# Two-layer adaptive-norm transformer trunk with differential and grouped-query attention

A Trainium2 kernel in raw Bass, and a series of changes to it. Each change is traced through the code, then its result is given.

The kernel gives each engine its own program in one block and orders them only with semaphores. The sync engine streams weight quarters into `raw` and modulation tiles into `ada_w`. ScalarE and VectorE split each weight block into a high and a low part, and TensorE adds three matmuls per contraction tile and token tile into the PSUM tensor `pair`. The two attention stages are software pipelines of 16 units: TensorE makes scores, transposes and value products, ScalarE takes exponentials and copies out of PSUM, and VectorE takes maxima, normalises and forms the low part. Pairs of full and free semaphores in `slots`, with counters such as `a_ready`, `oh_ready` and `h_ready`, say when a buffer may be read or overwritten.

## The inputs

The reference program's inputs, by name, type and shape:

~~~text
x: float32 [1, 256, 2048]
c: float32 [1, 2048]
w_ada: float32 [2, 2048, 12288]
b_ada: float32 [2, 12288]
ln_mix_g: float32 [2, 2048]
ln_mix_b: float32 [2, 2048]
ln_mlp_g: float32 [2, 2048]
ln_mlp_b: float32 [2, 2048]
w_up: float32 [2, 2048, 8192]
w_down: float32 [2, 8192, 2048]
a_w_qkv: float32 [1, 2048, 6144]
a_w_o: float32 [1, 2048, 2048]
a_lambda_q1: float32 [1, 128]
a_lambda_k1: float32 [1, 128]
a_lambda_q2: float32 [1, 128]
a_lambda_k2: float32 [1, 128]
a_subln_g: float32 [1, 256]
b_w_qkv: float32 [1, 2048, 2560]
b_b_qkv: float32 [1, 2560]
b_sinks: float32 [1, 32]
b_w_o: float32 [1, 2048, 2048]
b_b_o: float32 [1, 2048]
~~~

## The kernel

This version passes the check below. Parts that the changes do not touch are left out, as marked.

~~~python
import math
from contextlib import ExitStack
import numpy as np
import concourse.bass as bass
from concourse import mybir
F32 = mybir.dt.float32
F32R = mybir.dt.float32r
BF16 = mybir.dt.bfloat16
ALU = mybir.AluOpType
ACT = mybir.ActivationFunctionType
AX_X = mybir.AxisListType.X
ds = bass.ds
P = 128
D = 2048
S = 256
NT = S // P
DEPTH = 2
KT = D // P
NC = 512
NCH = D // NC
SUB = 8
SPLITS = 4
RAW = 4
DFF = 4 * D
QUARTERS = DFF // D
HA, DHA = 8, 128
HB, DHB, KVB = 32, 64, 4
THETA = 10000.0
EPS = 1e-5
ALPHA = (2 * DEPTH) ** 0.25
LAM_INIT = 0.8 - 0.6 * math.exp(-0.3 * 0)
SCALE_A = DHA ** -0.5
SCALE_B = DHB ** -0.5
ADA_W = 1024
ADA_SLOTS = 4
MASKED = -1e30
T0_B = 1 + 3 * 2 + 8 + 4 * QUARTERS
MOD = {(0, "a"): 0, (0, "m"): 2, (1, "a"): 4, (1, "m"): 6}
ADA_FAST = ([0, 1, 2, 3, 4, 5, 6, 7, 7], [0, 0, 1, 2, 2, 3, 4])
ADA_SLOW = ([0, 2, 4, 6], [0, 2, 4, 6], [0, 1, 2, 4, 6], [0, 2, 4])
class Count:
    def __init__(self):
        self.n, self.it, self.per = 0, None, 0
    def at(self, plus=0, times=1, over=1):
        v = ((self.n // over) + plus) * times
        if self.it is None:
            return v
        assert self.per % over == 0
        step = self.per // over * times
        return self.it * step + v if step else v
# ... lines 51 to 63 left out
    def counts(self):
        return dict(block=self.block, ada=self.ada, t0=self.t0, t1=self.t1, rope=self.rope, up=self.up)
# ... lines 66 to 75 left out
def trunk(nc, x_in, c_in, w_ada, b_ada, ln_mix_g, ln_mix_b, ln_mlp_g, ln_mlp_b, w_up, w_down,
          a_w_qkv, a_w_o, a_lambda_q1, a_lambda_k1, a_lambda_q2, a_lambda_k2, a_subln_g,
          b_w_qkv, b_b_qkv, b_sinks, b_w_o, b_b_o, ident_in, mask_in, rope_a_in, rope_b_in, out):
    with ExitStack() as ctx:
        place = [-(-nc.sbuf_base // 32) * 32]
        def sb(name, shape, dt=F32, at=None):
            if at is None:
                at = place[0]
                place[0] += -(-int(np.prod(shape[1:])) * 4 // 32) * 32
            return nc.alloc_sbuf_tensor_at(name, shape, dt, offset=at)
        def sem(name):
            return ctx.enter_context(nc.semaphore(name))
# ... lines 88 to 96 left out
        x = sb("x", [P, NT, D])
        y = sb("y", [P, NT, D])
        ada_w = sb("ada_w", [P, ADA_SLOTS, ADA_W])
        acc = sb("acc", [P, 2, ADA_W])
        gate = sb("gate", [P, D])
        bc = sb("bc", [P, 2, 2, NC])
        work = sb("work", [P, 3, NT, NC])
        ident = sb("ident", [P, P])
        ones = sb("ones", [P, P])
        mask32 = sb("mask32", [P, 2, P])
        mask = sb("mask", [P, 2, P], BF16)
        ident16 = sb("ident16", [P, P], BF16)
        rope_a = sb("rope_a", [P, NT, 3, DHA // 2])
        rope_b = sb("rope_b", [P, NT, 3, DHB // 2])
        cvec = sb("cvec", [P, P])
        lnvec = sb("lnvec", [P, 4, DEPTH, KT])
        bvec = sb("bvec", [P, DEPTH * 6 * KT])
        mod = sb("mod", [P, 8 * KT])
        s1 = sb("s1", [P, KT])
        s2 = sb("s2", [P, KT])
        stats = sb("stats", [P, NT, NCH, 6])
# ... lines 118 to 125 left out
        R, RR, SQ = work[:, 0], work[:, 1], work[:, 2]
# ... lines 127 to 131 left out
        def p_a(u):
            return R[:, u % 2].rearrange("p (h k) -> p h k", h=2)
        def a_a(u):
            return RR[:, 0, (u % 2) * 2 * P:(u % 2 + 1) * 2 * P]
        def at_a(u):
            return RR[:, 1, (u % 2) * 2 * P:(u % 2 + 1) * 2 * P]
        def on_(u):
            return SQ[:, 0, (u % 2) * 2 * P:(u % 2 + 1) * 2 * P]
        junk = SQ[:, 1, 0:2 * P]
        def p_b(u):
            return work[:, u % 2].rearrange("p t (h k) -> p (t h) k", h=2)
        pair = ctx.enter_context(nc.psum_tensor("pair", [P, 2, NT, NC], F32))
        turn = ctx.enter_context(nc.psum_tensor("turn", [P, 2, 2 * NC], F32))
        T = [turn[:, 0].rearrange("p (k s) -> p k s", s=S), turn[:, 1].rearrange("p (k s) -> p k s", s=S)]
# ... lines 146 to 189 left out
        def chunk(tile):
            return tile.rearrange("p t n -> p (t n)").rearrange("p (k s) -> p k s", s=S)
# ... lines 192 to 194 left out
        def span(start, n):
            return slice(start, start + n) if isinstance(start, int) else ds(start, n)
        def w_rows(w, row, col):
            return w[span(row, 4 * P), span(col, NC)].rearrange("(k p) n -> p k n", p=P)
        def ada_src(layer, part, half, kt):
            col = part * D + half * ADA_W
            return w_ada[layer, kt * P:(kt + 1) * P, span(col, ADA_W)]
        block = ctx.enter_context(nc.Block())
        @block.sync
        def _(sp):
            st = State()
            def load_ada(src):
                a = st.ada
                wait(sp, ada_added, a.at(1))
                sp.dma_start(ada_w[:, a.n % ADA_SLOTS], src).then_inc(ada_arrived[a.n % ADA_SLOTS], 16)
                a.n += 1
            def load_block(src, ada=(), ada_of=None):
                b = st.block
                for q in range(RAW):
                    sp.wait_ge(lo_ready, b.at(0, SUB) + 2 * q + 2)
                    sp.dma_start(raw[:, q], src(q)).then_inc(raw_arrived[q], 16)
                    for n in ada:
                        if n // 2 == q:
                            load_ada(ada_of())
                b.n += 1
            def half_stream(layer, part, half):
                k = iter(range(KT))
                return lambda: ada_src(layer, part, half, next(k))
            sp.dma_start(ident[:], ident_in).then_inc(loads, 16)
            sp.dma_start(mask32[:], mask_in.rearrange("p (a k) -> p a k", a=2)).then_inc(loads, 16)
            sp.dma_start(rope_a[:], rope_a_in.rearrange("(t p) c f -> p t c f", p=P)).then_inc(loads, 16)
            sp.dma_start(rope_b[:], rope_b_in.rearrange("(t p) c f -> p t c f", p=P)).then_inc(loads, 16)
            for i, v in enumerate((a_lambda_q1, a_lambda_k1, a_lambda_q2, a_lambda_k2)):
                sp.dma_start(SQ[:, 0, i * P:(i + 1) * P], v[0].partition_broadcast(P)).then_inc(loads, 16)
            sp.dma_start(sink[:], b_sinks[0].partition_broadcast(P)).then_inc(loads, 16)
            sp.wait_ge(cleared, 1)
            sp.dma_start(R[0:KT, 0, 0:P], c_in.rearrange("o (k p) -> (o k) p", p=P)).then_inc(vec_in, 16)
            sp.dma_start(R[32:34, 0, 0:P], a_subln_g.rearrange("o (k p) -> (o k) p", p=P)).then_inc(vec_in, 16)
            for i, v in enumerate((ln_mix_g, ln_mix_b, ln_mlp_g, ln_mlp_b)):
                sp.dma_start(R[32 * i:32 * i + 32, 0, P:2 * P],
                             v.rearrange("l (k p) -> (l k) p", p=P)).then_inc(vec_in, 16)
            for l in range(DEPTH):
                sp.dma_start(R[0:96, 0, (2 + l) * P:(3 + l) * P],
                             b_ada[l:l + 1].rearrange("o (k p) -> (o k) p", p=P)).then_inc(vec_in, 16)
            sp.dma_start(x[:], x_in.rearrange("o (t p) d -> p (o t) d", p=P)).then_inc(x_loaded, 16)
            with sp.Fori(0, 2) as it:
                st.loop(it, dict(ada=2 * KT))
                for half in range(2):
# ... lines 243 to 245 left out
            def qkv_a(col):
                return lambda q: w_rows(a_w_qkv[0], q * 4 * P, col)
# ... lines 248 to 297 left out
            for j in range(NCH):
                sp.wait_ge(x_affine, 3 * NCH + j + 1)
                sp.dma_start(out_v[:, :, j * NC:(j + 1) * NC], x[:, :, j * NC:(j + 1) * NC]).then_inc(stored, 16)
            sp.wait_ge(stored, 16 * NCH)
        @block.scalar
        def _(act):
# ... lines 304 to 310 left out
            def block_done(b):
                act.wait_ge(used, (b + 1) * SUB + SPLITS)
            def block_(before=None, later=None, n0=0, n1=SUB, hooks=None):
                for n in range(n0, n1):
                    split_hi(n)
                    if before and n == 1:
                        before(st.block.at(-1), (st.block.n - 1) % 2)
                    if later and n == later[0]:
                        later[1]()
                    if hooks and n in hooks:
                        hooks[n]()
                if n1 == SUB:
                    st.block.n += 1
# ... lines 324 to 352 left out
            def load_bc(slot, *rows):
                wait(act, bc_free[slot], st.bc[slot])
                for i, (row, n) in enumerate(rows):
                    dst = bc[:, slot].rearrange("p a n -> p (a n)")[:, NC * i:NC * i + n]
                    act.dma_start(dst, row.partition_broadcast(P)).then_inc(bc_arrived[slot], 16)
                st.bc[slot] += 1
# ... lines 359 to 365 left out
            def norm(site):
                def xn(j):
                    if site == 0:
                        return
                    for t in range(NT):
                        act.activation(x[:, t, j * NC:(j + 1) * NC], x[:, t, j * NC:(j + 1) * NC], ACT.Identity,
                                       bias=nmr[:, t:t + 1], scale=rstd[:, t:t + 1]).then_inc(xn_ready, 1)
                def hi(j):
                    t = (st.t0, st.t1)[j % 2]
                    act.wait_ge(t_free[j % 2], t.at(1))
                    t.n += 1
                    act.activation(h_hi[:, 4 * j:4 * j + 4], chunk(work[:, 1 + j % 2]),
                                   ACT.Copy).then_inc(h_hi_ready, 1)
                if site:
                    act.wait_ge(nmr_ready, site)
                if site == 4:
                    for j in range(NCH):
                        xn(j)
                    return
                xn(0)
                xn(1)
                xn(2)
                hi(0)
                xn(3)
                for j in (1, 2, 3):
                    hi(j)
# ... lines 392 to 415 left out
            def attention_a():
                units = [(j, qt) for j in range(HA) for qt in range(NT)]
                def exps(u):
                    j, qt = units[u]
                    nk = (qt + 1) * P
                    full, free = slots[f"s{u % 2}"]
                    act.wait_ge(nb_ready, u + 1)
                    wait(act, a_ready, u - 1)
                    for h in range(2):
                        last = act.activation(p_a(u)[:, h, 0:nk], pair[:, u % 2, 0, h * 2 * P:h * 2 * P + nk],
                                              ACT.Exp, bias=small[:, u % 2, 1, h:h + 1], scale=SCALE_A,
                                              accum_out=small[:, u % 2, 2, h:h + 1])
                    last.then_inc(free, 1)
                def turned(u):
                    j, qt = units[u]
                    n = (qt + 1) * P
                    full, free = slots[f"a{u % 2}"]
                    act.wait_ge(full, u // 2 + 1)
                    if u >= 2:
                        act.wait_ge(slots["pv"][0], u - 1)
                    act.activation(at_a(u)[:, 0:n], turn[:, 0, (u % 2) * NC:(u % 2) * NC + n],
                                   ACT.Copy).then_inc(free, 1)
                def square(u):
                    act.wait_ge(slots["pv"][0], u + 1)
                    wait(act, ssq_ready, u)
                    wait(act, orstd_ready, u - 1)
                    act.activation(junk, turn[:, 1, 0:2 * P], ACT.Square, scale=1 / 16,
                                   accum_out=small[:, u % 2, 4, 0:1]).then_inc(ssq_ready, 1)
                def hi(u):
                    j, qt = units[u]
                    act.wait_ge(slots["ot"][0], u + 1)
                    for e in range(2):
                        last = act.activation(h_hi[:, 2 * j + e, qt * P:(qt + 1) * P],
                                              turn[:, 1, NC + e * P:NC + (e + 1) * P], ACT.Copy,
                                              scale=gsub[:, e:e + 1])
                    last.then_inc(oh_ready, 1)
                for i in range(len(units) + 5):
                    if 0 <= i - 5 < len(units):
                        hi(i - 5)
                    if i < len(units):
                        exps(i)
                    if 0 <= i - 2 < len(units):
                        turned(i - 2)
                    if 0 <= i - 3 < len(units):
                        square(i - 3)
            block_(n1=SPLITS)
            attention_a()
            block_(n0=SPLITS)
            for j in range(1, NCH):
                block_()
            def mlp(layer, site):
                st.t1.n += (6, 2)[layer]
                block_(n1=SPLITS)
                norm(site)
                load_affine(0)()
                load_affine(1)()
                block_(n0=SPLITS, hooks={5: load_affine(2), 6: load_affine(3)})
                per = dict(block=8, t0=4, up=4)
                with act.Fori(0, QUARTERS - 1) as it:
# ... lines 475 to 491 left out
            def load_qkv_bias(j):
                return lambda: load_bc(0, (b_b_qkv[0, j * NC:(j + 1) * NC], NC))
# ... lines 494 to 504 left out
            def attention_b():
                units = [(g, qt) for g in range(HB // 4) for qt in range(NT)]
                def exps(u):
                    g, qt = units[u]
                    nk = (qt + 1) * P
                    full, free = slots[f"s{u % 2}"]
                    act.wait_ge(nb_ready, 2 * HA + u + 1)
                    if u >= 2:
                        act.wait_ge(slots["a0"][0], HA + u - 1)
                        act.wait_ge(den_ready, u - 1)
                    for h in range(4):
                        act.activation(p_b(u)[:, h, 0:nk],
                                       pair[:, u % 2].rearrange("p t (h k) -> p (t h) k", h=2)[:, h, 0:nk],
                                       ACT.Exp, bias=small[:, u % 2, 1, h:h + 1], scale=SCALE_B,
                                       accum_out=small[:, u % 2, 2, h:h + 1])
                    act.activation(small[:, u % 2, 4], small[:, u % 2, 3], ACT.Exp,
                                   scale=SCALE_B).then_inc(free, 1)
                def turned(u):
                    g, qt = units[u]
                    full, free = slots["a0"]
                    act.wait_ge(full, HA + u + 1)
                    if u >= 2:
                        act.wait_ge(slots["pv"][0], 2 * HA + u - 1)
                    act.activation(et_b[u % 2][:, :, 0:(qt + 1) * P],
                                   turn[:, 0].rearrange("p (h k) -> p h k", h=4)[:, :, 0:(qt + 1) * P],
                                   ACT.Copy).then_inc(free, 1)
                def hi(u):
                    g, qt = units[u]
                    act.wait_ge(slots["ot"][0], 2 * HA + u + 1)
                    act.activation(h_hi[:, 2 * g:2 * g + 2, qt * P:(qt + 1) * P],
                                   turn[:, 1, NC:NC + 2 * P].rearrange("p (e q) -> p e q", e=2),
                                   ACT.Copy).then_inc(oh_ready, 1)
                for i in range(len(units) + 4):
                    if 0 <= i - 4 < len(units):
                        hi(i - 4)
                    if i < len(units):
                        exps(i)
                    if 0 <= i - 1 < len(units):
                        turned(i - 1)
            attention_b()
            st.t1.n += 2
            load_bc(0, (b_b_o[0, 0:2 * NC], 2 * NC))
            load_bc(1, (b_b_o[0, 2 * NC:4 * NC], 2 * NC))
            block_(n0=SPLITS)
            for j in range(1, NCH):
                block_()
            ln_rows["now"] = (ln_mix_g[1], ln_mix_b[1])
            mlp(1, 3)
            ln_rows["now"] = (ln_mlp_g[1], ln_mlp_b[1])
# ... lines 554 to 559 left out
        def _(dve):
            st = State()
            def link(ins):
                st.steps += 1
                ins.then_inc(step, 1)
                dve.wait_ge(step, st.steps)
# ... lines 566 to 589 left out
            def gate_out(half, slot=None):
                def run():
                    sl = half if slot is None else slot
                    bc_wait(sl, 1)
                    dve.wait_ge(t_full[1], st.t1.at(1))
                    dve.scalar_tensor_tensor(gate[:, half * ADA_W:(half + 1) * ADA_W], turn[:, 1], 1.0,
                                             bc[:, sl].rearrange("p a n -> p (a n)"),
                                             ALU.add, ALU.add).then_inc(t_free[1], 1)
                    st.t1.n += 1
                    dve.wait_ge(t_free[1], st.t1.at())
                    dve.sem_inc(bc_free[sl], 1)
                return run
# ... lines 602 to 604 left out
            def block_done(b):
                dve.wait_ge(used, (b + 1) * SUB + SPLITS)
            def block_(before=None, later=None, n0=0, n1=SUB, ada=(), hooks=None):
                for n in range(n0, n1):
                    split_lo(n)
                    if before and n == 1:
                        before(st.block.at(-1), (st.block.n - 1) % 2)
                    if later and n == 4:
                        later()
                    for m in ada:
                        if m == n:
                            ada_tile()
                    if hooks and n in hooks:
                        hooks[n]()
                if n1 == SUB:
                    st.block.n += 1
            def over_t(row):
                return row.unsqueeze(1).broadcast_to([P, NT, NC])
# ... lines 623 to 642 left out
            def down_last(j):
                def run(b, pp):
                    down_add(j)(b, pp)
                    dve.wait_ge(evacuated, b + 3)
                    link(dve.tensor_tensor(cols(y, j), cols(y, j), over_t(gate[:, j * NC:(j + 1) * NC]), ALU.mult))
                    dve.wait_ge(x_affine, st.affine)
                    residual(j)
                return run
# ... lines 651 to 658 left out
            def out_b(j):
                def run(b, pp):
# ... lines 661 to 668 left out
                    link(dve.tensor_tensor(cols(y, j), cols(y, j), over_t(gate[:, j * NC:(j + 1) * NC]), ALU.mult))
                    dve.wait_ge(x_affine, st.affine)
                    residual(j)
                return run
# ... lines 673 to 680 left out
            def norm(site, layer=0, g=0):
# ... lines 682 to 701 left out
                def u(j):
# ... lines 703 to 711 left out
                    t.n += 1
                def lo(j):
                    dve.wait_ge(h_hi_ready, 4 * site + j + 1)
                    dve.tensor_tensor(h_lo[:, 4 * j:4 * j + 4], chunk(work[:, 1 + j % 2]),
                                      h_hi[:, 4 * j:4 * j + 4].bitcast(F32), ALU.subtract).then_inc(h_ready, 1)
# ... lines 717 to 724 left out
                st.h += 4
            def affine(site, j):
                def run():
                    bc_wait(j % 2, 2)
                    dve.wait_ge(xn_ready, 8 * (site - 1) + 2 * j + 2)
                    link(dve.tensor_tensor(cols(x, j), cols(x, j), over_t(bc[:, j % 2, 0]), ALU.mult))
                    dve.tensor_tensor(cols(x, j), cols(x, j), over_t(bc[:, j % 2, 1]), ALU.add).then_inc(x_affine, 1)
                    st.affine += 1
                    dve.wait_ge(x_affine, st.affine)
                    dve.sem_inc(bc_free[j % 2], 1)
                return run
            dve.sem_inc(lo_ready, SUB)
            dve.sem_inc(ada_added, ADA_SLOTS)
            dve.sem_inc(evacuated, 2)
            dve.wait_ge(loads, 16 * 9)
            quad = SQ[:, 0].rearrange("p (i v e) -> p i v e", i=2, v=2)
            prod = SQ[:, 1, 0:2 * P].rearrange("p (i e) -> p i e", i=2)
            link(dve.tensor_tensor(prod, quad[:, :, 0], quad[:, :, 1], ALU.mult))
            dve.tensor_reduce(lam[:, 0:2], prod, AX_X, ALU.add).then_inc(lam_in, 1)
            dve.tensor_scalar(sink[:], sink[:], 1 / SCALE_B, None, ALU.mult)
            dve.tensor_copy(mask[:], mask32[:])
            link(dve.tensor_copy(ident16[:], ident[:]))
            dve.wait_ge(silu_e, 1)
            e = RR[0:KT, 0, 0:P]
            link(dve.tensor_scalar(e, e, 1.0, None, ALU.add))
            link(dve.reciprocal(e, e))
            dve.tensor_tensor(R[0:KT, 0, 0:P], R[0:KT, 0, 0:P], e, ALU.mult).then_inc(silu_ready, 1)
            dve.wait_ge(silu_e, 2)
            link(dve.tensor_tensor(lam[:, 4:5], lam[:, 3:4], lam[:, 2:3], ALU.subtract))
            link(dve.tensor_scalar(lam[:, 4:5], lam[:, 4:5], LAM_INIT, None, ALU.subtract))
            dve.wait_ge(t_free[0], 1)
            st.t0.n += 1
            link(dve.tensor_scalar(gsub[:], cvec[:, 32:34], 1.0 - LAM_INIT, None, ALU.mult))
            with dve.Fori(0, 2) as it:
                per = dict(ada=2 * KT, t1=2)
# ... lines 760 to 781 left out
            def attention_a():
                units = [(j, qt) for j in range(HA) for qt in range(NT)]
                def row_max(u):
                    j, qt = units[u]
                    nk = (qt + 1) * P
                    sm = small[:, u % 2]
                    dve.wait_ge(slots[f"s{u % 2}"][0], u // 2 + 1)
                    scores = pair[:, u % 2, 0].rearrange("p (h k) -> p h k", h=2)[:, :, 0:nk]
                    link(dve.tensor_reduce(sm[:, 0, 0:2], scores, AX_X, ALU.max))
                    dve.tensor_scalar(sm[:, 1, 0:2], sm[:, 0, 0:2], -SCALE_A, None, ALU.mult).then_inc(nb_ready, 1)
                def combine(u):
                    j, qt = units[u]
                    nk = (qt + 1) * P
                    sm = small[:, u % 2]
                    dve.wait_ge(slots[f"s{u % 2}"][1], u // 2 + 1)
                    wait(dve, slots[f"a{u % 2}"][0], u // 2)
                    link(dve.reciprocal(sm[:, 5, 0:2], sm[:, 2, 0:2]))
                    dve.tensor_tensor(sm[:, 6, 0:1], sm[:, 5, 1:2], lam[:, 4:5], ALU.mult)
                    link(dve.tensor_scalar(a_a(u)[:, 0:nk], p_a(u)[:, 0, 0:nk], sm[:, 5, 0:1], None, ALU.mult))
                    dve.scalar_tensor_tensor(a_a(u)[:, 0:nk], p_a(u)[:, 1, 0:nk], sm[:, 6, 0:1],
                                             a_a(u)[:, 0:nk], ALU.mult, ALU.add).then_inc(a_ready, 1)
                def normed(u):
                    dve.wait_ge(orstd_ready, u + 1)
                    wait(dve, slots["ot"][0], u - 1)
                    dve.tensor_scalar(on_(u), turn[:, 1, 0:2 * P], small[:, u % 2, 7, 0:1], None,
                                      ALU.mult).then_inc(slots["pv"][1], 1)
                def lo(u):
                    j, qt = units[u]
                    dve.wait_ge(oh_ready, u + 1)
                    for e in range(2):
                        at = (slice(None), 2 * j + e, slice(qt * P, (qt + 1) * P))
                        ins = dve.scalar_tensor_tensor(h_lo[at], turn[:, 1, NC + e * P:NC + (e + 1) * P],
                                                       gsub[:, e:e + 1], h_hi[at].bitcast(F32),
                                                       ALU.mult, ALU.subtract)
                    ins.then_inc(h_ready, 1)
                for i in range(len(units) + 5):
                    if 0 <= i - 5 < len(units):
                        lo(i - 5)
                    if 0 <= i - 4 < len(units):
                        normed(i - 4)
                    if i < len(units):
                        row_max(i)
                    if 0 <= i - 1 < len(units):
                        combine(i - 1)
                st.h += len(units)
            attention_a()
            block_(n0=3, ada=[max(n, 3) for n in ADA_FAST[1]], hooks={6: gate_out(1)})
            for j in range(1, NCH):
                block_(before=out_a(j - 1))
            def mlp(layer, site, g, drain_before):
                block_(n1=3)
                drain_before(st.block.at(-1), (st.block.n - 1) % 2)
                norm(site, layer, g)
                block_(n0=3, hooks={4 + j: affine(site, j) for j in range(4)})
                dve.wait_ge(y_clear, (1, 3)[layer])
                beside = layer == 0
# ... lines 838 to 843 left out
                               ada=ADA_SLOW[i % 4] if beside else (), hooks=hooks)
                    st.end(QUARTERS - 1, per)
                for i in range(7):
                    block_(before=down_last(i - 4) if i >= 4 else None, later=up_lo(i) if i < 4 else None,
                           ada=ADA_FAST[i % 2] if i < 4 else (), hooks={6: gate_out(i // 2)} if i in (1, 3) else None)
            mlp(0, 1, 0, out_a(3))
            block_(n1=3)
            down_last(3)(st.block.at(-1), (st.block.n - 1) % 2)
            norm(2, 0, 2)
            block_(n0=3, ada=[max(n, 3) for n in ADA_FAST[0]], hooks={4 + j: affine(2, j) for j in range(4)})
            block_(before=qkv_bias, ada=ADA_FAST[1], hooks={6: gate_out(0, 1)})
            block_(before=qkv_bias, ada=ADA_FAST[0])
            block_(before=qkv_bias, ada=ADA_FAST[1], hooks={6: gate_out(1, 1)})
            block_(before=qkv_bias)
            st.t0.n += 4
            block_(n1=3)
            qkv_bias(st.block.at(-1), (st.block.n - 1) % 2)
            st.t0.n += 2
            dve.tensor_copy(v_b, R[:, :, 256:512]).then_inc(vb_ready, 1)
            def attention_b():
                units = [(g, qt) for g in range(HB // 4) for qt in range(NT)]
                first = 2 * HA
                def row_max(u):
                    g, qt = units[u]
                    nk = (qt + 1) * P
                    sm = small[:, u % 2]
                    sk = sink[:, 4 * g:4 * g + 4]
                    dve.wait_ge(slots[f"s{u % 2}"][0], HA + u // 2 + 1)
                    scores = pair[:, u % 2].rearrange("p t (h k) -> p (t h) k", h=2)[:, :, 0:nk]
                    link(dve.tensor_reduce(sm[:, 0], scores, AX_X, ALU.max))
                    link(dve.tensor_tensor(sm[:, 0], sm[:, 0], sk, ALU.max))
                    dve.tensor_tensor(sm[:, 3], sk, sm[:, 0], ALU.subtract)
                    dve.tensor_scalar(sm[:, 1], sm[:, 0], -SCALE_B, None, ALU.mult).then_inc(nb_ready, 1)
                def denominator(u):
                    sm = small[:, u % 2]
                    dve.wait_ge(slots[f"s{u % 2}"][1], HA + u // 2 + 1)
                    link(dve.tensor_tensor(sm[:, 5], sm[:, 2], sm[:, 4], ALU.add))
                    dve.reciprocal(sm[:, 6], sm[:, 5]).then_inc(den_ready, 1)
                def normed(u):
                    dve.wait_ge(slots["pv"][0], first + u + 1)
                    wait(dve, slots["ot"][0], first + u - 1)
                    dve.wait_ge(den_ready, u + 1)
                    dve.tensor_tensor(on_(u).rearrange("p (h e) -> p h e", h=4),
                                      turn[:, 1, 0:2 * P].rearrange("p (h e) -> p h e", h=4),
                                      small[:, u % 2, 6].unsqueeze(2).broadcast_to([P, 4, DHB]),
                                      ALU.mult).then_inc(slots["pv"][1], 1)
                def lo(u):
                    g, qt = units[u]
                    dve.wait_ge(oh_ready, first + u + 1)
                    at = (slice(None), slice(2 * g, 2 * g + 2), slice(qt * P, (qt + 1) * P))
                    dve.tensor_tensor(h_lo[at], turn[:, 1, NC:NC + 2 * P].rearrange("p (e q) -> p e q", e=2),
                                      h_hi[at].bitcast(F32), ALU.subtract).then_inc(h_ready, 1)
                for i in range(len(units) + 4):
                    if 0 <= i - 4 < len(units):
                        lo(i - 4)
                    if 0 <= i - 3 < len(units):
                        normed(i - 3)
                    if i < len(units):
                        row_max(i)
                    if 0 <= i - 1 < len(units):
                        denominator(i - 1)
                st.h += len(units)
            attention_b()
            block_(n0=3, ada=[max(n, 3) for n in ADA_FAST[0]])
            block_(before=out_b(0), ada=ADA_FAST[1], hooks={6: mod_out(1, 4, 7, 0)})
            block_(before=out_b(1), ada=ADA_FAST[0])
            block_(before=out_b(2), ada=ADA_FAST[1], hooks={6: mod_out(1, 4, 7, 1)})
            mlp(1, 3, 0, out_b(3))
            down_last(3)(st.block.at(-1), (st.block.n - 1) % 2)
            norm(4)
            for j in range(NCH):
                affine(4, j)()
        @block.gpsimd
        def _(pool):
            st = State()
            def link(ins):
                st.steps += 1
                ins.then_inc(pstep, 1)
                pool.wait_ge(pstep, st.steps)
            def power(out_, in_, s):
                pool.tensor_tensor(out_, in_, minus_half[:, 0:in_.shape[-1]], ALU.pow).then_inc(s, 1)
            def site(i):
                pool.wait_ge(var_ready, i)
                power(rstd[:, 0:2], rstd[:, 2:4], rstd_ready)
            def rotate(evac, turned, table, n, half, dst):
                wait(pool, evacuated, evac)
                wait(pool, t_full[0], turned)
                flat = [t[:, :, 0:n * 2 * half].rearrange("p t (h e) -> p t h e", e=half) for t in (R, RR)]
                by = [t[:, :, 0:n * 2 * half].rearrange("p t (h a e) -> p t h a e", a=2, e=half) for t in (R, SQ)]
# ... lines 933 to 940 left out
            link(pool.memset(minus_half[:], -0.5))
            pool.wait_ge(loads, 16 * 9)
            pool.wait_ge(h_ready, 4)
            with pool.Fori(0, 8) as it:
# ... lines 945 to 981 left out
        def _(pe):
            st = State()
            tcount = (st.t0, st.t1)
            def turn_tile(i, src):
                wait(pe, t_free[i], tcount[i].at())
                for k in range(4):
                    for t in range(NT):
                        mm = pe.transpose(T[i][:, k, t * P:(t + 1) * P], src[:, t, k * P:(k + 1) * P], ident[:])
                mm.then_inc(t_full[i], 1)
                tcount[i].n += 1
            def mod_sum():
# ... lines 993 to 995 left out
                for k in range(8):
                    mm = pe.matmul(turn[:, 1, k:k + 1], acc[:, half, k * P:(k + 1) * P], ones[:, 0:1],
                                   start=True, stop=True)
                mm.then_inc(t_full[1], 1)
                st.ada.n += KT
                st.t1.n += 1
            def gate_sum():
# ... lines 1003 to 1005 left out
                for k in range(2):
                    mm = pe.matmul(turn[:, 1, k * NC:(k + 1) * NC], ones[:], acc[:, half, k * NC:(k + 1) * NC],
                                   start=True, stop=True)
                mm.then_inc(t_full[1], 1)
                st.ada.n += KT
                st.t1.n += 1
# ... lines 1012 to 1014 left out
            def turn_roped():
                pe.wait_ge(roped, st.rope.at(1))
                turn_tile(0, RR)
                st.rope.n += 1
            def block_(hi, lo, hooks=None, needs=None):
                b = st.block
                pp = b.n % 2
                for n in range(SUB):
                    pe.wait_ge(lo_ready, b.at(0, SUB) + SUB + n + 1)
                    if n == 0:
                        pe.wait_ge(evacuated, b.at(1))
                    if needs and n in needs:
                        needs[n]()
                    for k in range(2):
                        kt = 2 * n + k
                        for t in range(NT):
                            o, at = pair[:, pp, t], slice(t * P, (t + 1) * P)
                            pe.matmul(o, hi[:, kt, at], w_hi[:, n % SPLITS, k], start=kt == 0, stop=False)
                            pe.matmul(o, hi[:, kt, at], w_lo[:, n % SPLITS, k], start=False, stop=False)
                            mm = pe.matmul(o, lo[:, kt, at], w_hi[:, n % SPLITS, k], start=False,
                                           stop=kt == KT - 1)
                    mm.then_inc(used, 1)
                    if hooks and n in hooks:
                        hooks[n]()
                b.n += 1
# ... lines 1040 to 1043 left out
            def norm(site):
                for j in range(NCH):
                    if site:
                        pe.wait_ge(xn_ready, 8 * (site - 1) + 2 * j + 2)
                    turn_tile(j % 2, x[:, :, j * NC:(j + 1) * NC])
            pe.sem_inc(used, SPLITS)
            pe.wait_ge(loads, 16 * 9)
            pe.wait_ge(vec_in, 16 * 8)
            pe.wait_ge(silu_ready, 1)
            for i in range(4):
                mm = pe.transpose(turn[:, 0, i * P:(i + 1) * P], R[:, 0, i * P:(i + 1) * P], ident[:])
            mm.then_inc(t_full[0], 1)
            st.t0.n += 1
            pe.wait_ge(x_loaded, 16)
# ... lines 1058 to 1078 left out
            def attention_a():
                units = [(j, qt) for j in range(HA) for qt in range(NT)]
                def scores(u):
                    j, qt = units[u]
                    nk = (qt + 1) * P
                    full, free = slots[f"s{u % 2}"]
                    wait(pe, free, u // 2)
                    for h in range(2):
                        o = pair[:, u % 2, 0, h * 2 * P:h * 2 * P + nk]
                        pe.matmul(o, qk_t[:, 2 * j + h, qt * P:(qt + 1) * P], qk_t[:, KT + 2 * j + h, 0:nk],
                                  start=True, stop=False)
                        mm = pe.matmul(o[:, qt * P:nk], ident16[:], mask[:, 1], start=False, stop=True)
                    mm.then_inc(full, 1)
                def turn_a(u):
                    j, qt = units[u]
                    full, free = slots[f"a{u % 2}"]
                    pe.wait_ge(a_ready, u + 1)
                    wait(pe, free, u // 2)
                    for k in range(qt + 1):
                        mm = pe.transpose(turn[:, 0, (u % 2) * NC + k * P:(u % 2) * NC + (k + 1) * P],
                                          a_a(u)[:, k * P:(k + 1) * P], ident[:])
                    mm.then_inc(full, 1)
                def values(u):
                    j, qt = units[u]
                    pe.wait_ge(slots[f"a{u % 2}"][1], u // 2 + 1)
                    wait(pe, slots["pv"][1], u)
                    for k in range(qt + 1):
                        mm = pe.matmul(turn[:, 1, 0:2 * P], at_a(u)[:, k * P:(k + 1) * P],
                                       v_a[:, k, 2 * P * j:2 * P * (j + 1)], start=k == 0, stop=k == qt)
                    mm.then_inc(slots["pv"][0], 1)
                for i in range(len(units) + 4):
                    if i < len(units):
                        scores(i)
                    if 0 <= i - 2 < len(units):
                        turn_a(i - 2)
                    if 0 <= i - 3 < len(units):
                        values(i - 3)
                    if 0 <= i - 4 < len(units):
                        turn_out(i - 4, i - 4, 4)
            def turn_out(u, total, base):
                pe.wait_ge(slots["pv"][1], total + 1)
                pe.wait_ge(h_ready, base + u)
                for e in range(2):
                    mm = pe.transpose(turn[:, 1, NC + e * P:NC + (e + 1) * P], on_(u)[:, e * P:(e + 1) * P], ident[:])
                mm.then_inc(slots["ot"][0], 1)
            pe.wait_ge(evacuated, st.block.at(2))
            pe.wait_ge(t_free[0], st.t0.at())
            pe.wait_ge(t_free[1], st.t1.at())
# ... lines 1127 to 1165 left out
            for a in range(2):
                wait(pe, t_free[0], st.t0.at())
                for k in range(4):
                    for t in range(NT):
                        mm = pe.transpose(T[0][:, k, t * P:(t + 1) * P], kz[:, t, 2 * a + k // 2, k % 2], ident[:])
                mm.then_inc(t_full[0], 1)
                st.t0.n += 1
            def attention_b():
                units = [(g, qt) for g in range(HB // 4) for qt in range(NT)]
                first = 2 * HA
                def scores(u):
                    g, qt = units[u]
                    nk = (qt + 1) * P
                    full, free = slots[f"s{u % 2}"]
                    pe.wait_ge(free, HA + u // 2)
                    for h in range(4):
                        o = pair[:, u % 2, h // 2, (h % 2) * 2 * P:(h % 2) * 2 * P + nk]
                        pe.matmul(o, qk_t[:, 2 * g + h // 2, qt * P:(qt + 1) * P],
                                  qk_t[:, KT + 2 * (g // 2) + h % 2, 0:nk], start=True, stop=False)
                        m = mask[:].rearrange("p a k -> p (a k)")[:, (1 - qt) * P:2 * P]
                        mm = pe.matmul(o, ident16[:], m, start=False, stop=True)
                    mm.then_inc(full, 1)
                def turn_e(u):
                    g, qt = units[u]
                    full, free = slots["a0"]
                    pe.wait_ge(slots[f"s{u % 2}"][1], HA + u // 2 + 1)
                    pe.wait_ge(free, HA + u)
                    for h in range(4):
                        for k in range(qt + 1):
                            mm = pe.transpose(turn[:, 0, (2 * h + k) * P:(2 * h + k + 1) * P],
                                              p_b(u)[:, h, k * P:(k + 1) * P], ident[:])
                    mm.then_inc(full, 1)
                def values(u):
                    g, qt = units[u]
                    pe.wait_ge(slots["a0"][1], HA + u + 1)
                    pe.wait_ge(slots["pv"][1], first + u)
                    for h in range(4):
                        for k in range(qt + 1):
                            mm = pe.matmul(turn[:, 1, h * DHB:(h + 1) * DHB], et_b[u % 2][:, h, k * P:(k + 1) * P],
                                           v_b[:, k, (g // 2) * DHB:(g // 2 + 1) * DHB], start=k == 0, stop=k == qt)
                    mm.then_inc(slots["pv"][0], 1)
                for i in range(len(units) + 3):
                    if i < len(units):
                        scores(i)
                    if 0 <= i - 1 < len(units):
                        turn_e(i - 1)
                    if 0 <= i - 2 < len(units):
                        values(i - 2)
                    if 0 <= i - 3 < len(units):
                        turn_out(i - 3, first + i - 3, 28)
# ... lines 1216 to 1227 left out
_INS = ['x', 'c', 'w_ada', 'b_ada', 'ln_mix_g', 'ln_mix_b', 'ln_mlp_g', 'ln_mlp_b', 'w_up', 'w_down',
# ... lines 1229 to 1241 left out
def kernel(**inputs):
# ... lines 1243 to 1246 left out
    for name in _INS:
        a = np.ascontiguousarray(inputs[name])
        arrays[f"in_{name}_dram"] = a
        args.append(nc.dram_tensor(f"in_{name}_dram", a.shape, mybir.dt.from_np(a.dtype), kind="ExternalInput").ap())
    for name, a in shape_constants().items():
        arrays[f"const_{name}_dram"] = a
        args.append(nc.dram_tensor(f"const_{name}_dram", a.shape, F32, kind="ExternalInput").ap())
    args.append(nc.dram_tensor("out_0_dram", (1, S, D), F32, kind="ExternalOutput").ap())
# ... lines 1255 to 1258 left out
~~~

## The check

Each version is built for the chip and then run in the instruction-level simulator with its race detector on. The run must end, and the outputs must be finite and agree with the reference within bounds. A version can fail by a data race (a PSUM bank conflict among them), a semaphore race, a deadlock, NaN or inf, wrong values, a read of memory that it has not written, or a refusal by the build. The simulator fills memory that was never written with NaN and refuses most reads of bytes that still belong to an earlier tile.

## Change 1, to the kernel above

This one passes the check and is taken as given; a later change starts from it.

~~~diff
--- before.py
+++ after.py
@@ -535,12 +535,12 @@
                                    turn[:, 1, NC:NC + 2 * P].rearrange("p (e q) -> p e q", e=2),
                                    ACT.Copy).then_inc(oh_ready, 1)
                 for i in range(len(units) + 4):
-                    if 0 <= i - 4 < len(units):
-                        hi(i - 4)
                     if i < len(units):
                         exps(i)
                     if 0 <= i - 1 < len(units):
                         turned(i - 1)
+                    if 0 <= i - 3 < len(units):
+                        hi(i - 3)
             attention_b()
             st.t1.n += 2
             load_bc(0, (b_b_o[0, 0:2 * NC], 2 * NC))
~~~

## Change 2, to the kernel above

~~~diff
--- before.py
+++ after.py
@@ -450,14 +450,14 @@
                                               scale=gsub[:, e:e + 1])
                     last.then_inc(oh_ready, 1)
                 for i in range(len(units) + 5):
-                    if 0 <= i - 5 < len(units):
-                        hi(i - 5)
                     if i < len(units):
                         exps(i)
+                    if 0 <= i - 1 < len(units):
+                        turned(i - 1)
                     if 0 <= i - 2 < len(units):
-                        turned(i - 2)
-                    if 0 <= i - 3 < len(units):
-                        square(i - 3)
+                        square(i - 2)
+                    if 0 <= i - 4 < len(units):
+                        hi(i - 4)
             block_(n1=SPLITS)
             attention_a()
             block_(n0=SPLITS)
~~~

In the ScalarE loop of `attention_a`, the change runs `turned`, `square` and `hi` one unit sooner each and moves `hi` to the iteration's end. Two things are to be checked: whether `turned(i - 1)` gets its `turn_a` tile without needing later ScalarE work, and whether the `values` that `square(i - 2)` awaits can finish while VectorE's `lo` and `normed` keep their order and `hi(i - 4)` comes after.

At ScalarE iteration 4, `turned(3)` asks the full side of `a1` for 2, the increment of `turn_a(3)`. That transpose asks `a_ready` for 4, from `combine(3)` in VectorE iteration 4. `combine(3)` asks the free side of `s1` for 2, which `exps(3)` supplies, and the full side of `a1` for 1, which `turn_a(1)` gave before `turned(1)` could run. `exps(3)` and `turned(1)` are earlier ScalarE work, so the first place holds.

`square(2)` comes next, and its `act.wait_ge(slots["pv"][0], u + 1)` asks for 3. The third increment is that of `values(2)`, whose `wait(pe, slots["pv"][1], u)` asks for 2 before it overwrites `turn[:, 1, 0:2 * P]`. `normed(0)` gave 1, and the second increment belongs to `normed(1)`. VectorE reaches that in iteration 5, behind `lo(0)`, and the `dve.wait_ge(oh_ready, u + 1)` of `lo(0)` asks for 1 while the count is 0.

`hi(0)` raises that count, and ScalarE queues `hi(0)` after `square(2)` in iteration 4. ScalarE therefore waits for TensorE, TensorE for VectorE and VectorE for ScalarE, and none of them moves again.

Verdict: it deadlocks.

Result: the version deadlocked.

~~~text
DeadlockException: Deadlock detected!
simulate(): machine quiescent with 14 timeline(s) still parked — deadlock:
  Core 0: ACT waits for PE, PE waits for DVE, DVE waits for ACT.
  The program has branches, so an instruction said to be still to come may never run.
  Core 0: ACT is stuck at I-2615 (EventSemaphore, just before kernel.py:442): pv_full (Sem149) is 2 and must be >= 3. PE I-9579 (Matmult, kernel.py:1106) would add 1, but PE is stuck at it; 29 more instructions would add to it.
  Core 0: PE is stuck at I-9579 (Matmult, kernel.py:1106): pv_free (Sem150) is 1 and must be >= 2. DVE I-5543 (TensorScalarPtr, kernel.py:806) would add 1, but comes 2 instructions after I-5540, where DVE is stuck; 30 more instructions would add to it.
[cut]
~~~

## Change 3, on top of change 1

~~~diff
--- before.py
+++ after.py
@@ -5,7 +5,6 @@
 from concourse import mybir
 F32 = mybir.dt.float32
 F32R = mybir.dt.float32r
-BF16 = mybir.dt.bfloat16
 ALU = mybir.AluOpType
 ACT = mybir.ActivationFunctionType
 AX_X = mybir.AxisListType.X
@@ -103,9 +102,7 @@
         work = sb("work", [P, 3, NT, NC])
         ident = sb("ident", [P, P])
         ones = sb("ones", [P, P])
-        mask32 = sb("mask32", [P, 2, P])
-        mask = sb("mask", [P, 2, P], BF16)
-        ident16 = sb("ident16", [P, P], BF16)
+        mask = sb("mask", [P, 2, P])
         rope_a = sb("rope_a", [P, NT, 3, DHA // 2])
         rope_b = sb("rope_b", [P, NT, 3, DHB // 2])
         cvec = sb("cvec", [P, P])
@@ -221,7 +218,7 @@
                 k = iter(range(KT))
                 return lambda: ada_src(layer, part, half, next(k))
             sp.dma_start(ident[:], ident_in).then_inc(loads, 16)
-            sp.dma_start(mask32[:], mask_in.rearrange("p (a k) -> p a k", a=2)).then_inc(loads, 16)
+            sp.dma_start(mask[:], mask_in.rearrange("p (a k) -> p a k", a=2)).then_inc(loads, 16)
             sp.dma_start(rope_a[:], rope_a_in.rearrange("(t p) c f -> p t c f", p=P)).then_inc(loads, 16)
             sp.dma_start(rope_b[:], rope_b_in.rearrange("(t p) c f -> p t c f", p=P)).then_inc(loads, 16)
             for i, v in enumerate((a_lambda_q1, a_lambda_k1, a_lambda_q2, a_lambda_k2)):
@@ -450,14 +447,14 @@
                                               scale=gsub[:, e:e + 1])
                     last.then_inc(oh_ready, 1)
                 for i in range(len(units) + 5):
-                    if 0 <= i - 5 < len(units):
-                        hi(i - 5)
                     if i < len(units):
                         exps(i)
+                    if 0 <= i - 1 < len(units):
+                        turned(i - 1)
                     if 0 <= i - 2 < len(units):
-                        turned(i - 2)
-                    if 0 <= i - 3 < len(units):
-                        square(i - 3)
+                        square(i - 2)
+                    if 0 <= i - 4 < len(units):
+                        hi(i - 4)
             block_(n1=SPLITS)
             attention_a()
             block_(n0=SPLITS)
@@ -742,8 +739,6 @@
             link(dve.tensor_tensor(prod, quad[:, :, 0], quad[:, :, 1], ALU.mult))
             dve.tensor_reduce(lam[:, 0:2], prod, AX_X, ALU.add).then_inc(lam_in, 1)
             dve.tensor_scalar(sink[:], sink[:], 1 / SCALE_B, None, ALU.mult)
-            dve.tensor_copy(mask[:], mask32[:])
-            link(dve.tensor_copy(ident16[:], ident[:]))
             dve.wait_ge(silu_e, 1)
             e = RR[0:KT, 0, 0:P]
             link(dve.tensor_scalar(e, e, 1.0, None, ALU.add))
@@ -814,15 +809,15 @@
                                                        gsub[:, e:e + 1], h_hi[at].bitcast(F32),
                                                        ALU.mult, ALU.subtract)
                     ins.then_inc(h_ready, 1)
-                for i in range(len(units) + 5):
-                    if 0 <= i - 5 < len(units):
-                        lo(i - 5)
-                    if 0 <= i - 4 < len(units):
-                        normed(i - 4)
+                for i in range(len(units) + 4):
                     if i < len(units):
                         row_max(i)
                     if 0 <= i - 1 < len(units):
                         combine(i - 1)
+                    if 0 <= i - 3 < len(units):
+                        normed(i - 3)
+                    if 0 <= i - 4 < len(units):
+                        lo(i - 4)
                 st.h += len(units)
             attention_a()
             block_(n0=3, ada=[max(n, 3) for n in ADA_FAST[1]], hooks={6: gate_out(1)})
@@ -894,14 +889,14 @@
                     dve.tensor_tensor(h_lo[at], turn[:, 1, NC:NC + 2 * P].rearrange("p (e q) -> p e q", e=2),
                                       h_hi[at].bitcast(F32), ALU.subtract).then_inc(h_ready, 1)
                 for i in range(len(units) + 4):
-                    if 0 <= i - 4 < len(units):
-                        lo(i - 4)
-                    if 0 <= i - 3 < len(units):
-                        normed(i - 3)
                     if i < len(units):
                         row_max(i)
                     if 0 <= i - 1 < len(units):
                         denominator(i - 1)
+                    if 0 <= i - 2 < len(units):
+                        normed(i - 2)
+                    if 0 <= i - 4 < len(units):
+                        lo(i - 4)
                 st.h += len(units)
             attention_b()
             block_(n0=3, ada=[max(n, 3) for n in ADA_FAST[0]])
@@ -1087,7 +1082,7 @@
                         o = pair[:, u % 2, 0, h * 2 * P:h * 2 * P + nk]
                         pe.matmul(o, qk_t[:, 2 * j + h, qt * P:(qt + 1) * P], qk_t[:, KT + 2 * j + h, 0:nk],
                                   start=True, stop=False)
-                        mm = pe.matmul(o[:, qt * P:nk], ident16[:], mask[:, 1], start=False, stop=True)
+                        mm = pe.matmul(o[:, qt * P:nk], ident[:], mask[:, 1], start=False, stop=True)
                     mm.then_inc(full, 1)
                 def turn_a(u):
                     j, qt = units[u]
@@ -1106,15 +1101,15 @@
                         mm = pe.matmul(turn[:, 1, 0:2 * P], at_a(u)[:, k * P:(k + 1) * P],
                                        v_a[:, k, 2 * P * j:2 * P * (j + 1)], start=k == 0, stop=k == qt)
                     mm.then_inc(slots["pv"][0], 1)
-                for i in range(len(units) + 4):
+                for i in range(len(units) + 3):
                     if i < len(units):
                         scores(i)
+                    if 0 <= i - 1 < len(units):
+                        turn_a(i - 1)
                     if 0 <= i - 2 < len(units):
-                        turn_a(i - 2)
+                        values(i - 2)
                     if 0 <= i - 3 < len(units):
-                        values(i - 3)
-                    if 0 <= i - 4 < len(units):
-                        turn_out(i - 4, i - 4, 4)
+                        turn_out(i - 3, i - 3, 4)
             def turn_out(u, total, base):
                 pe.wait_ge(slots["pv"][1], total + 1)
                 pe.wait_ge(h_ready, base + u)
@@ -1183,7 +1178,7 @@
                         pe.matmul(o, qk_t[:, 2 * g + h // 2, qt * P:(qt + 1) * P],
                                   qk_t[:, KT + 2 * (g // 2) + h % 2, 0:nk], start=True, stop=False)
                         m = mask[:].rearrange("p a k -> p (a k)")[:, (1 - qt) * P:2 * P]
-                        mm = pe.matmul(o, ident16[:], m, start=False, stop=True)
+                        mm = pe.matmul(o, ident[:], m, start=False, stop=True)
                     mm.then_inc(full, 1)
                 def turn_e(u):
                     g, qt = units[u]
~~~

The change feeds the mask matmuls float32 `mask` and `ident`, drops the BF16 copies, and moves steps of the attention loops on ScalarE, VectorE and TensorE. Two things are to be checked: whether the float32 mask matmuls add correctly to the scores already in `pair`, and whether the new order of `square`, `values`, `normed`, `hi` and `lo` leaves no cycle of waits.

`ident` and `mask` come from two of the nine setup DMAs, and TensorE passes `pe.wait_ge(loads, 16 * 9)` before any scores, so both have landed. The score matmul, with `start=True`, covers all `nk` columns of `o`. The mask matmul, with `start=False`, covers the same columns or the last 128. The Trainium skill's "PSUM — Partial Sum Buffer" says such a matmul adds where the written bit is set, so `mask` is added in float32.

In `attention_a`, `square(i - 2)` needs `values(i - 2)`, hence `turned(i - 2)` from ScalarE iteration i - 1 and `normed(i - 3)`. VectorE runs that `normed` ahead of `lo(i - 4)`. The last `lo` before it, `lo(i - 5)`, needs `hi(i - 5)`, one ScalarE iteration back. `hi(i - 4)` needs `turn_out(i - 4)`, queued before `values(i - 2)`.

In `attention_b`, `hi(i - 3)` needs `turn_out(i - 3)`, hence `lo(i - 4)`, which needs `hi(i - 4)`, already queued. Ahead of that `lo`, `normed(i - 2)` needs `values(i - 2)`, queued before that `turn_out`. No chain returns to its start, and every wait inside the attention steps is kept, so each buffer stays guarded as before.

Verdict: it passes the check.

Result: the version passed the check.

## Change 4, on top of change 3

~~~diff
--- before.py
+++ after.py
@@ -845,7 +845,7 @@
             block_(n1=3)
             down_last(3)(st.block.at(-1), (st.block.n - 1) % 2)
             norm(2, 0, 2)
-            block_(n0=3, ada=[max(n, 3) for n in ADA_FAST[0]], hooks={4 + j: affine(2, j) for j in range(4)})
+            block_(n0=3, ada=[n for n in ADA_FAST[0] if n > 2] + [3, 5, 6], hooks={4 + j: affine(2, j) for j in range(4)})
             block_(before=qkv_bias, ada=ADA_FAST[1], hooks={6: gate_out(0, 1)})
             block_(before=qkv_bias, ada=ADA_FAST[0])
             block_(before=qkv_bias, ada=ADA_FAST[1], hooks={6: gate_out(1, 1)})
~~~

The change redistributes VectorE's `ada_tile` calls in the block around `affine(2, j)`, moving some from step 3 to later steps. Two things are to be checked: whether the block still makes as many `ada_tile` calls as the sync engine's stream and the sums over `acc` expect, and whether `load_ada`'s waits on `ada_added` are met before VectorE needs the `raw` loads queued behind them.

`ADA_FAST[0]` is [0, 1, 2, 3, 4, 5, 6, 7, 7]. Clamped by `max(n, 3)` it gave nine calls, four of them at step 3. The new list is [3, 4, 5, 6, 7, 7] plus [3, 5, 6], again nine, with 2, 1, 2, 2 and 2 calls at steps 3 to 7. `block_` compares every entry with `n`, so list order has no effect. The next block's `ADA_FAST[1]` has seven, and 9 + 7 = 16 = `KT`, the length of `half_stream` and the step in `st.ada.n += KT`.

`ada_added` starts at `ADA_SLOTS` = 4 and load k asks for k + 1, so it needs k - 3 added tiles. Taking the stream's positions to be those of `ADA_FAST[0]`, `load_block` queues loads 0 to 3 before `raw[:, 2]` and loads 4 and 5 before `raw[:, 3]`. Those two need one and two added tiles, and step 3 supplies two, ahead of the quarters split from steps 4 and 6. Loads 6 to 8 precede the following block's `raw[:, 0]` and need up to five, reached at step 5. No needed quarter is held back.

Verdict: it passes the check.

Result: the version passed the check.
